# A change to a kernel

A Trainium2 kernel in Tile. Each change is traced through the code before it is run; then its result is given, and at the end why.

## The inputs

From the reference program:

~~~python
D_MODEL = 1024
BATCH = 1
SEQ = 512
DEPTH = 2
DEC_BATCH = 8
DEC_SEQ = 4
PAST_LEN = 4096
PAGE_SIZE = 128
N_BRANCH = 4
MIX_W = D_MODEL // N_BRANCH
POOL_WINDOWS = (2, 4, 8, 16)
POOL_GROUPS = len(POOL_WINDOWS)
POOL_GW = MIX_W // POOL_GROUPS
POOL_PAST = max(POOL_WINDOWS) - 1
RET_HEADS = 4
RET_DK = MIX_W // RET_HEADS
RET_DV = MIX_W // RET_HEADS
RET_CHUNK = 128
ROPE_BASE = 10000.0
SC_WIDTH = 3
RWKV_HEADS = 4
RWKV_HD = MIX_W // RWKV_HEADS
LORA_W = 64
LORA_A = 64
LORA_G = 128
RWKV_COLS = 3 * MIX_W + LORA_W + LORA_A + LORA_G
D_FF = 2816
FFN_WIDTH = 3
NORM_EPS = 1e-6
GN_EPS = 1e-6
RWKV_LN_EPS = 64e-5
L2_EPS = 1e-12
COL_POOL = 0
COL_RET = COL_POOL + MIX_W
COL_SC = COL_RET + 4 * MIX_W
COL_RWKV = COL_SC + 3 * MIX_W
COL_GATE = COL_RWKV + RWKV_COLS
IN_COLS = COL_GATE + N_BRANCH * D_MODEL
kernel_name = 'hybrid_pool_ret_sconv_rwkv7_step'
~~~

The reference program's inputs, by name, type and shape:

~~~text
x_prompt: float32 [1, 512, 1024]
x_sample: float32 [8, 4, 1024]
c_prompt: float32 [1, 1024]
c_sample: float32 [8, 1024]
state_pool: float32 [2, 8, 15, 256]
state_ret: float32 [2, 8, 4, 64, 64]
state_sconv: float32 [2, 8, 2, 256]
state_shift: float32 [2, 8, 1024]
state_wkv: float32 [2, 8, 4, 64, 64]
state_ffn: float32 [2, 8, 2, 5632]
w_ada: float32 [2, 1024, 6144]
b_ada: float32 [2, 6144]
norm1_g: float32 [2, 1024]
norm2_g: float32 [2, 1024]
w_in: float32 [2, 1024, 7168]
pool_w: float32 [2, 4, 64, 64]
pool_scale: float32 [2, 256]
sc_w: float32 [2, 3, 256]
rw_mu: float32 [2, 1024]
rw_w0: float32 [2, 256]
rw_w_lora: float32 [2, 64, 256]
rw_a0: float32 [2, 256]
rw_a_lora: float32 [2, 64, 256]
rw_g_lora: float32 [2, 128, 256]
rw_k_k: float32 [2, 256]
rw_k_a: float32 [2, 256]
rw_r_k: float32 [2, 4, 64]
rw_ln_g: float32 [2, 256]
rw_ln_b: float32 [2, 256]
w_br: float32 [2, 4, 256, 1024]
w_out: float32 [2, 1024, 1024]
w_up: float32 [2, 1024, 5632]
ffn_w: float32 [2, 3, 5632]
w_down: float32 [2, 2816, 1024]
final_g: float32 [1024]
~~~

## The kernel

This version passes the check below. Parts that the changes do not touch are left out, as marked.

~~~python
import math
from contextlib import ExitStack
import numpy as np
import concourse.bass as bass
import concourse.tile as tile
from concourse import mybir
from concourse._compat import with_exitstack
F32 = mybir.dt.float32
F32R = mybir.dt.float32r
AF = mybir.ActivationFunctionType
ALU = mybir.AluOpType
MUL, ADD, SUB, MAX = ALU.mult, ALU.add, ALU.subtract, ALU.max
D = 1024
SEQ = 512
NB = 8
DT = 4
TOK = SEQ + NB * DT
HALF = TOK // 2
PAST_LEN = 4096
D_FF = 2816
NU = 138
D_G, D_S, D_P = 15, 15, 15
KAPPA = -math.exp(-0.5)
RW_UNITS = [22, 23, 18, 19, 16, 17, 20, 21]
SC_UNITS = [10, 14, 12, 11, 15, 13]
PO_UNITS = [0, 1]
RET_UNITS = [2, 4, 6, 8, 3, 5, 7, 9]
FFN_PARTS = [(0, 8), (8, 12), (12, 16), (16, 22)]
C_IDENT, C_ONES, C_BONES, C_TRI, C_TRS, C_MSK, C_MSS, C_RETM, C_RETS, C_MST, C_BM, C_INVC, C_INVW, C_G512, C_G4, C_STK = (
    0, 128, 256, 416, 544, 576, 640, 704, 832, 864, 896, 904, 934, 936, 938, 384)
NCST = 940
P_G1, P_G2, P_BADA, P_PSC, P_SCW, P_MU, P_A0, P_KK, P_KA, P_RK, P_LNG, P_LNB, P_FFW, P_FG = (
    0, 8, 16, 64, 66, 72, 80, 82, 84, 86, 88, 90, 92, 224)
NPAR = 232
@with_exitstack
def tile_hybrid_step(ctx: ExitStack, tc: tile.TileContext, io: dict):
    nc = tc.nc
    V, S, G, PE = nc.vector, nc.scalar, nc.gpsimd, nc.tensor
    L = io["wst"].shape[0]
    cnt = [0]
    def nm(s):
        cnt[0] += 1
        return f"{s}_{cnt[0]}"
    base = ctx.enter_context(tc.tile_pool(name="base", bufs=1))
    parp = ctx.enter_context(tc.tile_pool(name="parp", bufs=2))
    t4p = ctx.enter_context(tc.tile_pool(name="t4p", bufs=14))
    zrp = ctx.enter_context(tc.tile_pool(name="zrp", bufs=10))
    zsp = ctx.enter_context(tc.tile_pool(name="zsp", bufs=5))
    wp = ctx.enter_context(tc.tile_pool(name="wp", bufs=4))
    drp = ctx.enter_context(tc.tile_pool(name="drp", bufs=2, space=bass.MemoryType.DRAM))
    psd = ctx.enter_context(tc.tile_pool(name="psd", bufs=3, space=bass.MemoryType.PSUM))
    psm = ctx.enter_context(tc.tile_pool(name="psm", bufs=5, space=bass.MemoryType.PSUM))
    def T4(dt=F32, w=(4, TOK)):
        return t4p.tile([128, *w], dt, tag="t4", name=nm("t4"))
    def ZR(n=562, dt=F32):
        return zrp.tile([128, n], dt, tag="zr", name=nm("zr"))
    def ZS(n):
        return zsp.tile([128, n], F32, tag="zs", name=nm("zs"))
    def PM():
        return psm.tile([128, 512], F32, tag="m", name=nm("pm"))
    def PD():
        return psd.tile([128, 512], F32, tag="d", name=nm("pd"))
    def smp(ap):
        return ap.rearrange("p (b t) -> p b t", t=DT)
    sc = base.tile([128, 8, 32], F32, name="sc")
    S.dma_start(sc, io["ct"])
    cst = base.tile([128, NCST], F32, name="cst")
    S.dma_start(cst[:, 0:C_TRI], io["cst"][:, 0:C_TRI])
    ident = cst[:, C_IDENT:C_IDENT + 128]
    ones = cst[:, C_ONES:C_ONES + 128]
    bones = cst[:, C_BONES:C_BONES + 128]
    eps = base.tile([128, 4], F32, name="eps")
    V.memset(eps[:, 3:4], 1e-6)
# ... lines 74 to 77 left out
    for l in range(L):
        pars.append(parp.tile([128, NPAR], F32, tag="par", name=nm("par")))
# ... lines 80 to 82 left out
    def extra_t4():
        t = T4(F32R, w=(2176,))
        return t[:, 0:1024], t[:, 1024:2048]
    order = [(l, u) for l in range(L) for u in range(NU)]
    wpos, held, subs, raw_q = [0], set(), {}, []
    def load_raw():
        l, u = order[wpos[0] + len(raw_q)]
        raw = wp.tile([128, 1024], F32, tag="raw", name=nm("raw"), bufs=3)
        nc.sync.dma_start(raw, io["wst"][l, u])
        raw_q.append((l, u, raw))
    def load_next(n=10):
        if not raw_q:
            load_raw()
        l, u, raw = raw_q.pop(0)
        wpos[0] += 1
        dst = extra_pools.get((l, u))
        if dst is None:
            hi = wp.tile([128, 1024], F32R, tag="whi", name=nm("whi"))
            lo = wp.tile([128, 1024], F32R, tag="wlo", name=nm("wlo"))
# ... lines 102 to 105 left out
        def sub():
            if subs.pop((l, u), None):
                (G if (l, u) in ((0, 1), (0, 2)) else V).tensor_tensor(out=lo, in0=raw, in1=hi, op=SUB)
        subs[(l, u)] = sub
        later(n, sub)
        wloaded[(l, u)] = (hi, lo)
    def fill():
        while wpos[0] < len(order):
            x = order[wpos[0]] in extra_pools
            if not x and len(held) == 4:
                break
            load_next()
            if x:
                break
    def done(l, u):
        held.discard((l, u))
        fill()
    def getw(l, u):
        while (l, u) not in wloaded:
            load_next()
        if (l, u) in subs:
            subs[(l, u)]()
        return wloaded[(l, u)]
    def mm3(ps, w, s, x, first, last):
        hi, lo = w
        a, b = hi[:, s * 128:(s + 1) * 128], lo[:, s * 128:(s + 1) * 128]
        xh, xl = x
        PE.matmul(ps, lhsT=a, rhs=xh, start=first, stop=False)
        PE.matmul(ps, lhsT=a, rhs=xl, start=False, stop=False)
        PE.matmul(ps, lhsT=b, rhs=xh, start=False, stop=last)
        nmm[0] += 3
        slot()
    nmm, gens, laters = [0], [], []
    def later(n, fn):
        laters.append((nmm[0] + n, fn))
    def flush(everything=True):
        while True:
            due = next((e for e in laters if everything or e[0] <= nmm[0]), None)
            if due is None:
                return
            laters.remove(due)
            due[1]()
    def spawn(g, after=0, slack=0, first=True):
        e = {"due": nmm[0] + abs(after), "pe": after >= 0, "g": g, "slack": slack, "tile": False, "first": first}
        gens.append(e)
        return e
    def step(e):
        with tc.high_priority() if e["first"] else ExitStack():
            d = next(e["g"], None)
        if d is None:
            gens.remove(e)
            return
        d, e["tile"], e["first"] = (*d, e["first"])[:3] if isinstance(d, tuple) else (d, False, e["first"])
        e["due"], e["pe"] = nmm[0] + abs(d), d >= 0
    def slot():
        flush(False)
        for e in [e for e in gens if not e["pe"] and nmm[0] >= e["due"]]:
            step(e)
        due = [e for e in gens if e["pe"] and nmm[0] >= e["due"]]
        urgent = [e for e in due if not e["slack"]]
        tiled = any(e["tile"] for e in urgent)
        for e in due:
            late = nmm[0] - e["due"]
            if tiled or late >= (1 if urgent else 4) * e["slack"]:
                step(e)
    def finish(e):
        flush()
        while e in gens:
            step(e)
            flush()
    HS = [(0, HALF), (HALF, TOK)]
    def unit(w, s0, xs, half):
        ps = PD()
        c0, c1 = HS[half]
        n = len(xs)
        for k, (xh, xl) in enumerate(xs):
            mm3(ps[:, :HALF], w, s0 + k, (xh[:, c0:c1], xl[:, c0:c1]), k == 0, k == n - 1)
        return ps
    sgc = ZR(256)
    S.activation(sgc, sc.rearrange("p k j -> p (k j)"), AF.Sigmoid)
    V.tensor_tensor(out=sc.rearrange("p k j -> p (k j)"), in0=sc.rearrange("p k j -> p (k j)"), in1=sgc, op=MUL)
    mods = [parp.tile([128, 48, 9], F32, tag="mod", name=nm("mod")) for _ in range(L)]
    scl = [parp.tile([128, 2, 8, 9], F32, tag="scl", name=nm("scl")) for _ in range(L)]
    def scales(l, secs, ks):
        m = mods[l].rearrange("p (s k) j -> p s k j", k=8)
        for i, (q, pg) in enumerate(((1, P_G1), (4, P_G2))):
            if q in secs:
                V.scalar_tensor_tensor(
                    out=scl[l][:, i, ks, :], in0=m[:, q, ks, :], scalar=1.0,
                    in1=pars[l][:, pg:pg + 8][:, ks].unsqueeze(2).broadcast_to([128, ks.stop - ks.start, 9]), op0=ADD, op1=MUL)
    def ada_first(k):
        ps = PM()
# ... lines 198 to 208 left out
        V.tensor_tensor(
            out=mods[0].rearrange("p (s k) j -> p s k j", k=8)[:, 0:2, k, :],
            in0=ps[:, 256:274].rearrange("p (s j) -> p s j", s=2),
            in1=pars[0][:, P_BADA:P_BADA + 16].rearrange("p (s k) -> p s k", k=8)[:, :, k:k + 1].broadcast_to([128, 2, 9]),
# ... lines 213 to 215 left out
    def ada(l, secs, ns, pair, load, gap):
        W = 256 * ns
        steps = [(q, k) for q in secs[::ns] for k in range(8)]
        nxt = [load(*x) for x in steps[:pair]]
        yield gap
        close = None
        for i in range(0, len(steps), pair):
            cur = nxt
            sec, k0 = steps[i]
            if k0 == 0:
                ps = PM()
            for k, raw in enumerate(cur, k0):
                for n in range(4):
                    PE.matmul(ps[32 * n:32 * n + 32, 0:W], lhsT=sc[:, k, :], rhs=raw[:, W * n:W * n + W],
                              start=(k == 0), stop=(k == 7))
            if close:
                close()
                close = None
            nxt = [load(*x) for x in steps[i + pair:i + 2 * pair]]
            if k0 + pair == 8:
                sb = ZR(W)
                S.copy(sb, ps[:, 0:W])
                def close(sec=sec, sb=sb):
                    pt = PM()
                    for q in range(2 * ns):
                        PE.transpose(pt[:, q * 128:(q + 1) * 128], sb[:, q * 128:(q + 1) * 128], ident)
                    V.tensor_tensor(
                        out=mods[l][:, 8 * sec:8 * sec + 8 * ns, :].rearrange("p (n q) j -> p n q j", q=2 * ns),
                        in0=pt[:, 0:W].rearrange("p (q n j) -> p n q j", q=2 * ns, n=4)[:, :, :, 0:9],
                        in1=pars[l][:, P_BADA + 8 * sec:P_BADA + 8 * sec + 8 * ns].rearrange("p (n q) -> p n q", q=2 * ns).unsqueeze(3)
                        .broadcast_to([128, 4, 2 * ns, 9]), op=ADD)
                    scales(l, range(sec, sec + ns), slice(0, 8))
            yield gap
        close()
    def ada_load(l, ns, wide):
        def f(sec, k):
            if wide:
                t = T4(w=(2176,))[:, 0:1024 * ns]
            else:
                t = wp.tile([128, 1024], F32, tag="raw", name=nm("raw"), bufs=3)
            nc.sync.dma_start(t.rearrange("p (s n) -> p s n", s=ns), io["wada"][l, sec:sec + ns, k].rearrange("s p n -> p s n"))
            return t
        return f
    def xk(xt, k):
        return xt[k // 4][:, k % 4, :]
    def sum_sq(acc, x, eng=V):
        sq = ZR(x.shape[1])
        S.activation(sq, x, AF.Square)
        if acc is None:
            return sq
        later(5, lambda: eng.tensor_tensor(out=acc, in0=acc, in1=sq, op=ADD))
        return acc
    def rstd_sqrt(acc):
        flush()
        ps = PM()
        PE.matmul(ps[:, 0:HALF], lhsT=ones, rhs=acc, start=True, stop=True)
        rs = ZR(HALF)
        S.activation(rs, ps[:, 0:HALF], AF.Sqrt, bias=EPS6)
        return rs
    def mod_prompt(u, k, half, sA, shA):
        npc = HALF if half == 0 else SEQ - HALF
        S.activation(u[:, :npc], u[:, :npc], AF.Identity, bias=shA[:, k, 0:1], scale=sA[:, k, 0:1])
    def mod_samples(u, k, half, sA, shA):
        if half == 1:
            us = smp(u[:, SEQ - HALF:HALF])
            V.tensor_tensor(out=us, in0=us, in1=sA[:, k, 1:9].unsqueeze(2).broadcast_to([128, NB, DT]), op=MUL)
            V.tensor_tensor(out=us, in0=us, in1=shA[:, k, 1:9].unsqueeze(2).broadcast_to([128, NB, DT]), op=ADD)
    def hilo_of(k, half, hh):
        c0, c1 = HS[half]
        return hh[k // 4][:, k % 4, c0:c1], hh[2 + k // 4][:, k % 4, c0:c1]
    def norm_half(xt, half, acc, sA, shA, hh):
        c0, c1 = HS[half]
        rs = rstd_sqrt(acc)
        yield -8
        V.reciprocal(rs, rs)
        yield -10
        us = {}
        for i in range(11):
            if i < 8:
                us[i] = ZR(HALF)
                V.tensor_tensor(out=us[i], in0=xk(xt, i)[:, c0:c1], in1=rs, op=MUL)
            if 0 <= i - 1 < 8:
                mod_samples(us[i - 1], i - 1, half, sA, shA)
                mod_prompt(us[i - 1], i - 1, half, sA, shA)
            if 0 <= i - 2 < 8:
                S.copy(hilo_of(i - 2, half, hh)[0], us[i - 2])
            if 0 <= i - 3:
                hi, lo = hilo_of(i - 3, half, hh)
                (V if half else G).tensor_tensor(out=lo, in0=us[i - 3], in1=hi, op=SUB)
            yield -9 if half == 0 else -6
    def norm_final(xt, half, acc):
        c0, c1 = HS[half]
        rs = rstd_sqrt(acc)
        V.reciprocal(rs, rs)
        yield -6
        for k in range(8):
            x = xk(xt, k)[:, c0:c1]
            if k % 4 == 3:
                S.activation(x, x, AF.Copy, scale=pars[0][:, P_FG + k:P_FG + k + 1])
                G.tensor_tensor(out=x, in0=x, in1=rs, op=MUL)
            else:
                V.scalar_tensor_tensor(out=x, in0=x, scalar=pars[0][:, P_FG + k:P_FG + k + 1], in1=rs, op0=MUL, op1=MUL)
            (nc.sync if k % 2 else S).dma_start(io["o_y"][:, k:k + 1, c0:c1], xt[k // 4][:, k % 4:k % 4 + 1, c0:c1])
            yield -6
    def both_halves(run, norm):
        ng = None
        for half in range(2):
            acc = None
            for m in range(8):
                acc = sum_sq(acc, run(m, half), G if half and m < 6 else V)
                fill()
            if ng:
                finish(ng)
            ng = spawn(norm(half, acc), 24, first=False)
        return ng
    def new_hh():
        return [T4(F32R) for _ in range(4)]
    def ops_of(hh):
        return [(hh[k // 4][:, k % 4, :], hh[2 + k // 4][:, k % 4, :]) for k in range(8)]
    def residual(xt, m, ps, half, gate):
        c0, c1 = HS[half]
        npc = HALF if half == 0 else SEQ - HALF
        x = xk(xt, m)
        with tc.high_priority():
            V.scalar_tensor_tensor(out=x[:, c0:c0 + npc], in0=ps[:, :npc], scalar=gate[:, m, 0:1], in1=x[:, c0:c0 + npc],
                                   op0=MUL, op1=ADD)
            if half == 1:
                t = ZS(32)
                V.tensor_tensor(out=smp(t), in0=smp(ps[:, npc:HALF]),
                                in1=gate[:, m, 1:9].unsqueeze(2).broadcast_to([128, NB, DT]), op=MUL)
        if half == 1:
            V.tensor_tensor(out=x[:, SEQ:TOK], in0=x[:, SEQ:TOK], in1=t, op=ADD)
        return x[:, c0:c1]
    def par_rows(par):
        return slice(64 * par, 64 * par + 64)
    def kv_rows(par):
        return slice(64, 128) if par == 0 else slice(0, 64)
    def b_rows(q, p):
        return slice(64 * (1 - q) + 32 * p, 64 * (1 - q) + 32 * p + 32)
    def k_rows(q, p):
        return b_rows(q, 1 - p)
    def a_cols(q):
        return slice(32 * q, 32 * q + 32)
    def r_cols(q):
        return a_cols(1 - q)
    def g_rows(q, p):
        return slice(64 * p + 32 * q, 64 * p + 32 * q + 32)
    def ln_bones(src_halves, n, scale, bias, out, floor=None):
        for c0, c1 in HS:
            ps = PM()
            PE.matmul(ps[:, :HALF], lhsT=bones, rhs=src_halves[:, c0:c1], start=True, stop=True)
            if floor is not None:
                V.tensor_scalar(out=out[:, c0:c1], in0=ps[:, :HALF], scalar1=floor, scalar2=None, op0=MAX)
                S.activation(out[:, c0:c1], out[:, c0:c1], AF.Ln, bias=ZERO)
            else:
                S.activation(out[:, c0:c1], ps[:, :HALF], AF.Ln, bias=bias, scale=scale)
    def exp_half(out):
        S.activation(out[:, 0:TOK], out[:, 0:TOK], AF.Exp, scale=-0.5)
    def split_hilo(src, hi, lo, n=6):
        S.copy(hi, src)
        later(n, lambda: V.tensor_tensor(out=lo, in0=src, in1=hi, op=SUB))
    def rwkv(l, za, zb, M, yD):
        par = pars[l]
# ... lines 379 to 387 left out
        for p in range(2):
            sq = ZR(TOK)
            S.activation(sq, za[:, 2 + p, :], AF.Square, scale=par[:, P_KK + p:P_KK + p + 1])
            sqs.append(sq)
        yield 36
        for T0 in (0, 2, 4):
# ... lines 394 to 408 left out
        for p in range(2):
            rs = ZR(TOK)
            ln_bones(sqs[p], TOK, None, None, rs, floor=1e-24)
            rss.append(rs)
        for rs in rss:
            exp_half(rs)
# ... lines 415 to 426 left out
        LG = [T4(w=(17, 2, 64)) for _ in range(2)]
        BK = T4(w=(17, 2, 64))
# ... lines 429 to 442 left out
        def products(T, e1):
# ... lines 444 to 447 left out
            E = e1[:, 0:2 * n].rearrange("p (q x) -> p q x", q=2)
# ... lines 449 to 478 left out
        for T in range(5):
# ... lines 480 to 508 left out
            if T == 3:
                scr1 = drp.tile([64, 32, 32], F32, tag="scr1", name=nm("scr1"))
# ... lines 511 to 519 left out
        for p in range(2):
            rk = ZR(TOK)
            V.tensor_tensor(out=rk, in0=zb[:, p, :], in1=za[:, 2 + p, :], op=MUL)
            rks.append(rk)
        yield 20
        psA2 = PM()
# ... lines 526 to 539 left out
        scr2 = drp.tile([64, 16, 2, 32], F32, tag="scr2", name=nm("scr2"))
        zaf = za.rearrange("p a b -> p (a b)")
        Nb = zaf[:, 0:1024].rearrange("p (s t) -> p s t", t=32)
        X = zaf[:, 1024:1536].rearrange("p (s t) -> p s t", t=32)
# ... lines 544 to 547 left out
        XT = T4(w=(17, 128))
# ... lines 549 to 562 left out
        def substitute(s):
            nq, m = s // 2 + 1, 31 - s
            V.tensor_tensor(out=tm[:, 0:nq, 0:m], in0=X[:, 0:nq, s:s + 1].broadcast_to([128, nq, m]),
                            in1=Nb[:, s:s + 1, s + 1:32].broadcast_to([128, nq, m]), op=MUL)
            V.tensor_tensor(out=X[:, 0:nq, s + 1:32], in0=X[:, 0:nq, s + 1:32], in1=tm[:, 0:nq, 0:m], op=ADD)
# ... lines 568 to 579 left out
        def values(t0):
            psV = PM()
            for p in range(2):
                PE.transpose(psV[:, 128 * p:128 * p + 128], zb[:, 2 + p, t0:t0 + 128], ident)
            vT = M["pool"].tile([128, 2, 2, 64], F32, tag="vt", name=nm("vt"), bufs=2)
            S.copy(vT.rearrange("r p q i -> r (p q i)"), psV[:, 0:256])
            return vT
        def newZ(blocks):
            Z = [M["pool"].tile([128, 2, 2, 64], F32, tag=f"z{q}", name=nm("z"), bufs=2) for q in range(2)]
            for q in range(2):
                for p in range(2):
                    G.memset(Z[q][b_rows(q, p), :, p, :], 0.0)
                    for c, (vT, j) in enumerate(blocks):
                        V.tensor_copy(Z[q][k_rows(q, p), c, p, :], vT[32 * j:32 * j + 32, p, q, :])
            return Z
        def g_out(psG):
            gs = M["pool"].tile([128, 64], F32, tag="gs", name=nm("gs"), bufs=2)
            for q in range(2):
                for p in range(2):
                    r = g_rows(q, p)
                    (V.tensor_copy if q else S.copy)(gs[r], psG[r, 128 * q + 64 * p:128 * q + 64 * p + 64])
            return gs
        def sa_of(ch, gs, Zc):
            psS = PM()
            PE.matmul(psS[:, 0:64], lhsT=XT[:, ch, :], rhs=gs, start=True, stop=True)
            for q in range(2):
                for p in range(2):
                    r = b_rows(q, p)
                    (V.tensor_copy if q else S.copy)(Zc[q][r, p, :], psS[r, 0:64])
        def cols(x):
            return x.rearrange("r p t -> r (p t)")
# ... lines 611 to 620 left out
        Z = newZ([(vT, 0), (vT, 1)])
# ... lines 622 to 627 left out
        for ch in range(16):
# ... lines 629 to 660 left out
            if ch < 15:
                Zt, cn = (Z, 1) if c % 2 == 0 else (Zn, 0)
                E = M["pool"].tile([128, 2, 64], F32, tag="pt", name=nm("pt"), bufs=2)
# ... lines 664 to 672 left out
            else:
                Pn = M["pool"].tile([128, 2, 64], F32, tag="pn", name=nm("pn"), bufs=1)
# ... lines 675 to 677 left out
            if c % 2:
                Z = Zn
# ... lines 680 to 758 left out
    def retention(l, p, rt, M, yB):
# ... lines 760 to 778 left out
        for ps in pss:
            sm = ZR(512)
            V.tensor_tensor(out=sm.rearrange("j (T i) -> j T i", T=4), in0=ps.rearrange("j (T i) -> j T i", T=4),
                            in1=cst[:, C_RETM:C_RETM + 128].unsqueeze(1).broadcast_to([128, 4, 128]), op=MUL)
            sms.append(sm)
        yield 46, True
        ps = PM()
# ... lines 786 to 844 left out
        S.activation(S0, S0, AF.Copy, scale=cst[:, C_G4 + p:C_G4 + p + 1])
# ... lines 846 to 853 left out
        if p == 0:
            yB.append(T4(F32R))
        split_hilo(o, yB[0][:, 2 * p, :], yB[0][:, 2 * p + 1, :])
    def retentions(l, rts, M, yB):
        while not (M.get("ret0") and M.get("scan_done")):
            yield -6
        yield 18, True
        yield from retention(l, 0, rts[0], M, yB)
        while not M.get("ret1"):
            yield -6
        yield 18, True
        yield from retention(l, 1, rts[1], M, yB)
    def pad_evac(fn, dst, ps, half, pad):
        with tc.high_priority():
            if half == 0:
                fn(dst[:, pad:pad + HALF], ps[:, :HALF], slice(0, HALF))
            else:
                n = SEQ - HALF
                fn(dst[:, pad + HALF:pad + SEQ], ps[:, :n], slice(HALF, SEQ))
                d = dst[:, pad + SEQ:pad + SEQ + NB * (pad + DT)].rearrange("p (b t) -> p b t", b=NB)
                fn(d[:, :, pad:pad + DT], smp(ps[:, n:HALF]), None)
    def first_units(k):
        if k == 0:
            flush()
        xh, xl = hh[k // 4][:, k % 4, :], hh[2 + k // 4][:, k % 4, :]
        for half in range(2):
            c0, c1 = HS[half]
            for i in range(3):
                mm3(ps0[half][i][:, :HALF], wloaded[(0, i)], k, (xh[:, c0:c1], xl[:, c0:c1]), k == 0, k == 7)
    xs_dram = drp.tile([128, 8, TOK], F32, tag="xs", name="xs")
    xt = [T4(), T4()]
    for i in range(4):
        nc.sync.dma_start(xt[i // 2][:, 2 * (i % 2):2 * (i % 2) + 2], io["xT"][:, 2 * i:2 * i + 2])
    raws = []
    def raw_first(k):
        raws.append(T4(w=(2176,)))
        nc.sync.dma_start(raws[k][:, 0:2048], io["wada0"][k])
    for k in range(3):
# ... lines 892 to 895 left out
    for k in range(3, 4):
        raw_first(k)
    acc = None
    for k in range(8):
        acc = sum_sq(acc, xk(xt, k))
    flush()
    afs = [ada_first(k) for k in range(8)]
    rss = [rstd_sqrt(acc[:, c0:c1]) for c0, c1 in HS]
    for rs in rss:
        V.reciprocal(rs, rs)
    next(afs[0])
    hh = new_hh()
    ps0 = [[PD() for _ in range(3)], [PM() for _ in range(3)]]
    xh0 = [[xk(xt, k)[:, c0:c1] for c0, c1 in HS] for k in range(8)]
    def normed(k):
        for x, rs in zip(xh0[k], rss):
            V.tensor_tensor(out=x, in0=x, in1=rs, op=MUL)
    normed(0)
    for k in range(8):
# ... lines 915 to 921 left out
        for half in (1, 0):
            mod_samples(xh0[k][half], k, half, scl[0][:, 0], mods[0][:, 0:8, :])
            mod_prompt(xh0[k][half], k, half, scl[0][:, 0], mods[0][:, 0:8, :])
        if k < 7:
            normed(k + 1)
        for half in range(2):
# ... lines 928 to 939 left out
    for l in range(L):
        par = pars[l]
        mod = mods[l]
        mctx = ExitStack()
        mp = mctx.enter_context(tc.tile_pool(name=f"mix{l}", bufs=1, reuse_waits="tile"))
        M = {"pool": mp}
        ld = nc.sync if l == 0 else G
        M["lora"] = mp.tile([128, 768], F32, name=nm("lora"))
        ld.dma_start(M["lora"], io["lora"][l])
        pw = mp.tile([128, 2, 128], F32, name=nm("pw"))
        ld.dma_start(pw, io["poolw"][l])
        sinv = mp.tile([128, 3, 32], F32, name=nm("sinv"))
        M["sinv"] = [sinv[:, i] for i in range(3)]
        M["dec"] = mp.tile([128, 2, 24], F32, name=nm("dec"))
        M["oma"] = mp.tile([128, 2], F32, name=nm("oma"))
        M["rkb"] = mp.tile([128, 2, 128], F32, name=nm("rkb"))
        M["nkk"] = mp.tile([128, 2], F32, name=nm("nkk"))
        G.tensor_scalar(out=M["nkk"], in0=par[:, P_KK:P_KK + 2], scalar1=-1.0, scalar2=None, op0=MUL)
        omm = mp.tile([128, 8], F32, name=nm("omm"))
        spo = mp.tile([128, 2, NB, 15], F32, name=nm("spo"))
        ld.dma_start(spo, io["s_pool"][l])
        ssc = mp.tile([128, 2, NB, 2], F32, name=nm("ssc"))
        ld.dma_start(ssc, io["s_sc"][l])
        ssh = mp.tile([128, 8, NB], F32, name=nm("ssh"))
        ld.dma_start(ssh, io["s_shift"][l])
        osh = mp.tile([128, 8, 9], F32, name=nm("osh"))
        osc = mp.tile([128, 2, 9, 2], F32, name=nm("osc"))
        opo = mp.tile([128, 2, 9, 15], F32, name=nm("opo"))
# ... lines 968 to 975 left out
        def evac_rw(i, ps, half):
# ... lines 977 to 985 left out
            if half == 1:
                G.tensor_copy(osh[:, i, :], zt[:, SEQ:SEQ + 33:4])
                G.tensor_copy(zt[:, SEQ:SEQ + 32:4], ssh[:, i, :])
                later(0 if i == 7 else 6, lambda: V.scalar_tensor_tensor(
                    out=zt_[:, sl, :], in0=zt[:, 0:TOK], scalar=par[:, P_MU + i:P_MU + i + 1], in1=zt_[:, sl, :],
                    op0=MUL, op1=ADD))
# ... lines 992 to 1001 left out
        else:
            for i in (4, 5):
                extra_pools[(l, i)] = extra_t4
            for half in range(2):
                for i in range(6):
                    evac_rw(i, unit(getw(l, i), 0, hops, half), half)
                    if half:
                        done(l, i)
                    else:
                        fill()
                finish(ng)
            nfirst = 6
        for i in range(nfirst, 8):
            w = getw(l, i)
            for half in range(2):
                evac_rw(i, unit(w, 0, hops, half), half)
# ... lines 1018 to 1025 left out
        scs = {}
        def conv3(u, wcol, n=5):
            cv = ZR(560)
            S.activation(cv, u[:, 0:560], AF.Copy, scale=wcol(0))
            def rest():
                V.scalar_tensor_tensor(out=cv, in0=u[:, 1:561], scalar=wcol(1), in1=cv, op0=MUL, op1=ADD)
                V.scalar_tensor_tensor(out=cv, in0=u[:, 2:562], scalar=wcol(2), in1=cv, op0=MUL, op1=ADD)
            later(n, rest)
            return cv
        for j, uid in enumerate(SC_UNITS):
            w = getw(l, ui)
            p = uid % 2
            kind = ("C", "B", "h")[(uid - 10) // 2]
            for half in range(2):
# ... lines 1040 to 1046 left out
                elif kind == "h":
# ... lines 1048 to 1051 left out
                    C = scs["C"]
                    def fn(o, i, sl):
                        cin = C[:, sl] if sl is not None else smp(C[:, SEQ:TOK])
                        V.tensor_tensor(out=o, in0=i, in1=cin, op=MUL)
                    pad_evac(fn, scs["u"], ps, half, 2)
                    if half == 1:
                        u = scs["u"]
                        G.tensor_copy(osc[:, p], u[:, 512:562].rearrange("p (x t) -> p x t", t=2)[:, 0:25:3, :])
                        scs["cv"] = conv3(u, lambda t: par[:, P_SCW + 2 * t + p:P_SCW + 2 * t + p + 1])
                else:
                    cv = scs["cv"]
# ... lines 1063 to 1065 left out
                    if half == 1:
# ... lines 1067 to 1073 left out
                        def lows(p=p, cv=cv, ys=ys):
                            V.tensor_tensor(out=yC[:, 2 * p + 1, 0:SEQ], in0=cv[:, 0:SEQ], in1=yC[:, 2 * p, 0:SEQ], op=SUB)
                            V.tensor_tensor(out=yC[:, 2 * p + 1, SEQ:TOK], in0=ys, in1=yC[:, 2 * p, SEQ:TOK], op=SUB)
                        later(8, lows)
                        if p == 1:
                            G.dma_start(io["o_sc"][l], osc)
            done(l, ui)
            ui += 1
        acc = []
        mix = None
        def gates(ys, first, last, hooks=()):
# ... lines 1085 to 1087 left out
            def project(m, wb, wu, gss):
                y = ys()
                yops = [(y[:, 0, :], y[:, 1, :]), (y[:, 2, :], y[:, 3, :])]
                if first and m % 4 == 0:
                    acc.append(T4())
                a = acc[m // 4][:, m % 4, :]
                for half in range(2):
                    c0, c1 = HS[half]
# ... lines 1096 to 1101 left out
                    if last:
                        later(4, lambda a=a[:, c0:c1], hl=hilo_of(m, half, mix): split_hilo(a, *hl))
                if m % 4 == 3:
                    done(l, wu)
            todo = []
            lag = max(1, len(hooks))
            for m in range(8):
                if m % 4 == 0:
                    wb, wu = getw(l, ui), ui
                    ui += 1
                w = getw(l, ui)
                ui += 1
                gss = []
                for half in range(2):
                    ps = unit(w, 0, hops, half)
                    gs = ZR(HALF)
                    with tc.high_priority():
                        S.activation(gs, ps[:, :HALF], AF.Sigmoid)
                    gss.append(gs)
                done(l, ui - 1)
                if m < len(hooks):
                    hooks[m]()
                if m >= lag:
                    while todo:
                        project(*todo.pop(0))
                todo.append((m, wb, wu, gss))
            project(*todo.pop())
        gates(lambda: yC, True, False)
        yA = T4(F32R)
        mms = []
        for p, uid in enumerate(PO_UNITS):
            w = getw(l, ui)
            ui += 1
            pu = T4(w=(2176,))
# ... lines 1136 to 1138 left out
            for half in range(2):
                ps = unit(w, 0, hops, half)
                pad_evac(lambda o, i, sl: S.copy(o, i), u, ps, half, 15)
            done(l, ui - 1)
            G.tensor_copy(opo[:, p], u[:, 508:679].rearrange("p (b t) -> p b t", t=19)[:, :, 4:19])
            lo, al = slice(64, 128), slice(0, 128)
            adds = [(al, b2, u, 1), (lo if p == 0 else al, b4, b2, 2)] + ([(al, b2, b4, 4), (lo, b4, b2, 8)] if p else [])
            need = 0
            for i, (rows, o, x, sh) in enumerate(adds):
                need += sh
                later(6 + 8 * i, lambda rows=rows, o=o, x=x, sh=sh, f=need: V.tensor_tensor(
                    out=o[rows, f:679], in0=x[rows, f:679], in1=x[rows, f - sh:679 - sh], op=ADD))
            mm = ZR(TOK)
            def means(q, p=p, u=u, f=(b2, b4), mm=mm):
                r, f = par_rows(q), f[q]
                fs = f[r, 527:679].rearrange("p (b t) -> p b t", b=NB)[:, :, 15:19]
                us = u[r, 527:679].rearrange("p (b t) -> p b t", b=NB)[:, :, 15:19]
                iw = cst[r, C_INVW + p:C_INVW + p + 1]
                V.scalar_tensor_tensor(out=mm[r, 0:SEQ], in0=f[r, 15:527], scalar=iw, in1=u[r, 15:527], op0=MUL, op1=SUB)
                V.scalar_tensor_tensor(out=smp(mm[r, SEQ:TOK]), in0=fs, scalar=iw, in1=us, op0=MUL, op1=SUB)
                V.tensor_tensor(out=mm[r, 0:15], in0=f[r, 15:30], in1=cst[r, C_INVC + 15 * p:C_INVC + 15 * p + 15], op=MUL)
                V.tensor_tensor(out=mm[r, 0:15], in0=mm[r, 0:15], in1=u[r, 15:30], op=SUB)
            for q in range(2):
                later(6 + 8 * len(adds) + 8 * q, lambda q=q, f=means: f(q))
            mms.append(mm)
        G.dma_start(io["o_pool"][l], opo)
        def pool_linear(p):
            flush()
            ya = ZR(TOK)
            for half in range(2):
                c0, c1 = HS[half]
                ps = PM()
                PE.matmul(ps[:, :HALF], lhsT=pw[:, p, :], rhs=mms[p][:, c0:c1], start=True, stop=True)
                S.activation(ya[:, c0:c1], ps[:, :HALF], AF.Copy, scale=par[:, P_PSC + p:P_PSC + p + 1])
            split_hilo(ya, yA[:, 2 * p, :], yA[:, 2 * p + 1, :])
        gates(lambda: yA, False, False, [lambda: pool_linear(0), lambda: pool_linear(1)])
        rts = {}
        rets = spawn(retentions(l, rts, M, yB), -6)
        for j, uid in enumerate(RET_UNITS):
            p, kind = j // 4, j % 4
            w = getw(l, ui)
            ui += 1
            if kind == 0:
# ... lines 1182 to 1200 left out
            if kind < 2:
                for blk in range(4):
                    G.dma_start(qs[32 * blk:32 * blk + 32, :], qn[32 * (blk ^ 1):32 * (blk ^ 1) + 32, :])
                later(36, lambda qn=qn, t=tb[0]: V.tensor_tensor(out=qn, in0=qn, in1=t, op=MUL))
                later(36, lambda qs=qs, t=tb[1]: G.tensor_tensor(out=qs, in0=qs, in1=t, op=MUL))
                later(52, lambda o=rt[:, kind, :], qn=qn, qs=qs: V.tensor_tensor(out=o, in0=qn, in1=qs, op=ADD))
            done(l, ui - 1)
            if kind == 3:
                flush()
                M[f"ret{p}"] = True
        gates(lambda: yD[0], False, False, [lambda: None, lambda: finish(rw)])
        gates(lambda: yB[0], False, True, [lambda: None, lambda: finish(rets)])
        if l == 0:
            finish(ada0)
        mctx.close()
        wctx = ExitStack()
        wop = wctx.enter_context(tc.tile_pool(name=f"wo{l}", bufs=1, reuse_waits="tile"))
        def extra():
            return (wop.tile([128, 1024], F32R, name=nm("woh")), wop.tile([128, 1024], F32R, name=nm("wol")))
        for i in range(4):
            extra_pools[(l, ui + 4 + i)] = extra if i < 2 else extra_t4
        xt = [T4(), T4()]
        for i in range(2):
            nc.sync.dma_start(xt[i], xsrc[:, 4 * i:4 * i + 4])
        mops = ops_of(mix)
        hh = new_hh()
        o0, ui = ui, ui + 8
        def run_out(m, half):
            x = residual(xt, m, unit(getw(l, o0 + m), 0, mops, half), half, mod[:, 16:24, :])
            if half == 1:
                done(l, o0 + m)
            return x
        ng = both_halves(run_out, lambda half, acc: norm_half(xt, half, acc, scl[l][:, 1], mod[:, 24:32, :], hh))
        wctx.close()
        fctx = ExitStack()
        fp = fctx.enter_context(tc.tile_pool(name=f"ffn{l}", bufs=1, reuse_waits="tile"))
        sff = fp.tile([128, 44, NB, 2], F32, name=nm("sff"))
        G.dma_start(sff, io["s_ffn"][l])
        off = fp.tile([128, 44, 9, 2], F32, name=nm("off"))
        hops = ops_of(hh)
        if l + 1 < L:
            ada5 = spawn(ada(l, [5], 1, 2, ada_load(l, 1, True), 48), -60)
        upads = {}
        acts = {}
        def evac_up(j, s, ps, half):
            if half == 0:
                u = ZR(562)
                upads[(j, s)] = u
                G.memset(u[:, 0:2], 0.0)
                G.tensor_copy(u[:, 514:562].rearrange("p (b t) -> p b t", b=NB)[:, :, 0:2], sff[:, 22 * s + j])
            u = upads[(j, s)]
            pad_evac(lambda o, i, sl: S.copy(o, i), u, ps, half, 2)
            if half == 1:
                G.tensor_copy(off[:, 22 * s + j], u[:, 512:562].rearrange("p (x t) -> p x t", t=2)[:, 0:25:3, :])
        def finish_up(j):
            cvs = []
            for s in range(2):
                wc = P_FFW + 3 * (22 * s + j)
                cvs.append(conv3(upads.pop((j, s)), lambda t, wc=wc: par[:, wc + t:wc + t + 1], 16 + 14 * s))
            if j % 2 == 0:
                acts[j // 2] = T4(F32R)
            a = acts[j // 2]
            later(34, lambda: S.activation(cvs[0], cvs[0], AF.Silu))
            def product():
                pr = ZR(TOK)
                V.tensor_tensor(out=pr[:, 0:SEQ], in0=cvs[0][:, 0:SEQ], in1=cvs[1][:, 0:SEQ], op=MUL)
                sv = [cv[:, 512:560].rearrange("p (b t) -> p b t", t=6)[:, :, 2:6] for cv in cvs]
                V.tensor_tensor(out=smp(pr[:, SEQ:TOK]), in0=sv[0], in1=sv[1], op=MUL)
                later(8, lambda: split_hilo(pr, a[:, 2 * (j % 2), :], a[:, 2 * (j % 2) + 1, :]))
            later(46, product)
        def up_pairs(js, first=False):
            nonlocal ui
            if first:
                for half in range(2):
                    for i, j in enumerate(js):
                        for s in range(2):
                            evac_up(j, s, unit(getw(l, ui + 2 * i + s), 0, hops, half), half)
                            if half:
                                done(l, ui + 2 * i + s)
                            else:
                                fill()
                        if half:
                            finish_up(j)
                    finish(ng)
                ui += 2 * len(js)
                return
            for j in js:
                for s in range(2):
                    w = getw(l, ui)
                    ui += 1
                    for half in range(2):
                        evac_up(j, s, unit(w, 0, hops, half), half)
                    done(l, ui - 1)
                finish_up(j)
        def down(part):
            nonlocal ui
            k0, k1 = FFN_PARTS[part]
            K = k1 - k0
            aops = [(acts[k // 2][:, 2 * (k % 2), :], acts[k // 2][:, 2 * (k % 2) + 1, :]) for k in range(k0, k1)]
            base_u = ui
            ui += K
            def run(m, half):
                ps = PD()
                c0, c1 = HS[half]
                for k in range(K):
                    ti = m * K + k
                    w = getw(l, base_u + ti // 8)
                    xh, xl = aops[k]
                    mm3(ps[:, :HALF], w, ti % 8, (xh[:, c0:c1], xl[:, c0:c1]), k == 0, k == K - 1)
                x = residual(xt, m, ps, half, mod[:, 40:48, :])
                if half == 1:
                    for i in range(m * K // 8, (m + 1) * K // 8):
                        done(l, base_u + i)
                return x
            if part == 3:
                return run
            for m in range(8):
                for half in range(2):
                    run(m, half)
        for i in (4, 5):
            extra_pools[(l, ui + i)] = extra_t4
        up_pairs([0, 1, 2], True)
        up_pairs(range(3, 10))
        if l + 1 < L:
            finish(ada5)
            ada_next = spawn(ada(l + 1, range(6), 2, 2, ada_load(l + 1, 2, True), 60), -12)
        down(0)
        up_pairs(range(10, 14))
        down(1)
        up_pairs(range(14, 22))
        G.dma_start(io["o_ffn"][l], off)
        down(2)
        if l + 1 < L:
            finish(ada_next)
        for i in range(4, FFN_PARTS[3][1] - FFN_PARTS[3][0]):
            extra_pools[(l, ui + i)] = extra_t4
        if l + 1 < L:
            nxt = new_hh()
            ng = both_halves(
                down(3), lambda half, acc: norm_half(xt, half, acc, scl[l + 1][:, 0], mods[l + 1][:, 0:8, :], nxt))
            for i in range(2):
                nc.sync.dma_start(xs_dram[:, 4 * i:4 * i + 4], xt[i])
            xsrc = xs_dram
            hh = nxt
        else:
            finish(both_halves(down(3), lambda half, acc: norm_final(xt, half, acc)))
        fctx.close()
def _constants():
    c = np.zeros((128, NCST), np.float32)
    i = np.arange(128)
    r = np.arange(128) % 32
    c[:, C_IDENT:C_IDENT + 128] = np.eye(128)
    c[:, C_ONES:C_ONES + 128] = 1.0 / 1024
    c[:, C_BONES:C_BONES + 128] = (i[:, None] // 64 == i[None, :] // 64)
    same = (i[:, None] // 32 == i[None, :] // 32)
    c[:, C_TRI:C_TRI + 128] = KAPPA * (same & (i[:, None] <= i[None, :]))
    j = np.arange(32)
    same4 = (j[:, None] // 4 == j[None, :] // 4)
    c[:32, C_TRS:C_TRS + 32] = KAPPA * (same4 & (j[:, None] <= j[None, :]))
    c[:, C_MSK:C_MSK + 32] = r[:, None] < j[None, :]
    c[:, C_MSK + 32:C_MSK + 64] = r[:, None] <= j[None, :]
    s4 = (r[:, None] // 4 == j[None, :] // 4)
    c[:, C_MSS:C_MSS + 32] = s4 & (r[:, None] < j[None, :])
    c[:, C_MSS + 32:C_MSS + 64] = s4 & (r[:, None] <= j[None, :])
    for o in (C_MSK, C_MSS):
        c[0:64, o:o + 64] = np.roll(c[0:64, o:o + 64], 32, axis=1)
    c[:, C_RETM:C_RETM + 128] = i[:, None] <= i[None, :]
    c[:, C_RETS:C_RETS + 32] = s4 & (r[:, None] <= j[None, :])
    c[:, C_MST:C_MST + 32] = s4 & (r[:, None] > j[None, :])
    c[:, C_BM:C_BM + 8] = (r[:, None] // 4 == np.arange(8)[None, :])
    w = np.array([[2, 8], [4, 16]])[i // 64]
    for p in range(2):
        c[:, C_INVC + 15 * p:C_INVC + 15 * p + 15] = 1.0 / np.minimum(w[:, p:p + 1], np.arange(15)[None, :] + 1)
    c[:, C_INVW:C_INVW + 2] = 1.0 / w
    h = np.arange(4, dtype=np.float64)
    lg = np.log1p(-(2.0 ** (-5.0 - h)))
    for p in range(2):
        hp = 2 * p + i // 64
        c[:, C_G512 + p] = np.exp(lg[hp] * SEQ)
        c[:, C_G4 + p] = np.exp(lg[hp] * DT)
    c[:, C_STK:C_STK + 32] = r[:, None] == np.arange(32)[None, :]
    xinit = np.zeros((128, 16, 32), np.float32)
    for par in range(2):
        for q in range(16):
            xinit[64 * par:64 * par + 64, q, 2 * q + par] = 1.0
    half = 32
    inv = np.float32(10000.0) ** (-np.arange(half, dtype=np.float32) / np.float32(half))
    pos = np.concatenate([np.arange(SEQ), np.tile(PAST_LEN + np.arange(DT), NB)]).astype(np.float32)
    idx = np.concatenate([np.arange(SEQ), np.tile(np.arange(DT), NB)]).astype(np.float64)
    ang = (pos[None, :] * inv.astype(np.float32)[:, None]).astype(np.float32).astype(np.float64)
    cosv, sinv = np.cos(ang), np.sin(ang)
    d = i % 64
    cos = cosv[d % 32]
    sin = np.where(d[:, None] < 32, -1.0, 1.0) * sinv[d % 32]
    rope = np.zeros((4, 128, 2, TOK), np.float32)
    for p in range(2):
        g = lg[2 * p + i // 64][:, None]
        dq = np.exp(g * (idx + 1.0)[None, :])
        dk = np.exp(-g * (idx + 1.0)[None, :]) * 64.0 ** -0.5
        for kind, dd in ((0, dq), (1, dk)):
            rope[2 * kind + p, :, 0] = cos * dd
            rope[2 * kind + p, :, 1] = sin * dd
    return c, xinit, rope
def _tiles(w):
    k, m = w.shape
    return w.reshape(k // 128, 128, m // 128, 128).transpose(2, 0, 1, 3)
def _units(t):
    t = t.reshape(-1, 8, 128, 128)
    return t.transpose(0, 2, 1, 3).reshape(-1, 128, 1024)
def _stream(w_in, w_br, w_out, w_up, w_down):
    ti = _tiles(w_in)
    tb = [_tiles(w_br[n]) for n in range(4)]
    out = [_units(ti[RW_UNITS + SC_UNITS])]
    def branch(n):
        for h in range(0, 8, 4):
            out.append(_units(np.ascontiguousarray(tb[n][h:h + 4])))
            out.append(_units(ti[24 + 8 * n + h:28 + 8 * n + h]))
    branch(2)
    out.append(_units(ti[PO_UNITS]))
    branch(0)
    out.append(_units(ti[RET_UNITS]))
    branch(3)
    branch(1)
    out.append(_units(_tiles(w_out)))
    tu = _tiles(w_up)
    td = _tiles(w_down)
    def up(a, b):
        out.append(_units(tu[[x for j in range(a, b) for x in (j, 22 + j)]]))
    def down(part):
        a, b = FFN_PARTS[part]
        out.append(_units(np.ascontiguousarray(td[:, a:b])))
    up(0, 10)
    down(0)
    up(10, 14)
    down(1)
    up(14, 22)
    down(2)
    down(3)
    return np.concatenate(out, 0)
def _cols(v, n):
    return v.reshape(n, 128).T
def _pack(a):
    L = a["w_in"].shape[0]
    f = np.float32
    x = np.concatenate([a["x_prompt"].reshape(SEQ, D), a["x_sample"].reshape(NB * DT, D)], 0)
    io = {"xT": np.ascontiguousarray(x.T.reshape(8, 128, TOK).transpose(1, 0, 2))}
    ct = np.zeros((128, 8, 32), f)
    ct[:, :, 0] = _cols(a["c_prompt"][0], 8)
    for b in range(NB):
        ct[:, :, 1 + b] = _cols(a["c_sample"][b], 8)
    io["ct"] = ct
    io["wst"] = np.stack([_stream(a["w_in"][l], a["w_br"][l], a["w_out"][l], a["w_up"][l], a["w_down"][l]) for l in range(L)])
    io["wada"] = np.ascontiguousarray(a["w_ada"].reshape(L, 8, 128, 6, 1024).transpose(0, 3, 1, 2, 4))
    io["wada0"] = np.ascontiguousarray(
        a["w_ada"][0].reshape(8, 128, 6, 8, 128)[:, :, 0:2].transpose(3, 1, 2, 0, 4)).reshape(8, 128, 2048)
    par = np.zeros((L, 128, NPAR), f)
    lora = np.zeros((L, 128, 768), f)
    poolw = np.zeros((L, 128, 2, 128), f)
    rwt = [u - 16 for u in RW_UNITS]
    for l in range(L):
        par[l, :, P_G1:P_G1 + 8] = _cols(a["norm1_g"][l], 8)
        par[l, :, P_G2:P_G2 + 8] = _cols(a["norm2_g"][l], 8)
        par[l, :, P_BADA:P_BADA + 48] = _cols(a["b_ada"][l], 48)
        par[l, :, P_PSC:P_PSC + 2] = _cols(a["pool_scale"][l], 2)
        for t in range(3):
            par[l, :, P_SCW + 2 * t:P_SCW + 2 * t + 2] = _cols(a["sc_w"][l, t], 2)
            par[l, :, P_FFW + t:P_FFW + 132:3] = _cols(a["ffn_w"][l, t], 44)
        par[l, :, P_MU:P_MU + 8] = _cols(a["rw_mu"][l], 8)[:, rwt]
        for off, key in ((P_A0, "rw_a0"), (P_KK, "rw_k_k"), (P_KA, "rw_k_a"), (P_LNG, "rw_ln_g"), (P_LNB, "rw_ln_b")):
            par[l, :, off:off + 2] = _cols(a[key][l], 2)
        par[l, :, P_RK:P_RK + 2] = _cols(a["rw_r_k"][l].reshape(256), 2)
        par[l, :, P_FG:P_FG + 8] = _cols(a["final_g"], 8)
        lora[l, 0:64, 0:256] = a["rw_w_lora"][l]
        lora[l, 64, 0:256] = a["rw_w0"][l]
        lora[l, 64:128, 256:512] = a["rw_a_lora"][l]
        lora[l, :, 512:768] = a["rw_g_lora"][l]
        for g in range(4):
            q = 64 * (g % 2)
            poolw[l, q:q + 64, g // 2, q:q + 64] = a["pool_w"][l, g]
    io["par"], io["lora"], io["poolw"] = par, lora, poolw
    io["s_pool"] = np.ascontiguousarray(a["state_pool"].reshape(L, NB, 15, 2, 128).transpose(0, 4, 3, 1, 2))
    io["s_sc"] = np.ascontiguousarray(a["state_sconv"].reshape(L, NB, 2, 2, 128).transpose(0, 4, 3, 1, 2))
    io["s_shift"] = np.ascontiguousarray(a["state_shift"].reshape(L, NB, 8, 128).transpose(0, 3, 2, 1)[:, :, rwt])
# ... lines 1484 to 1490 left out
def _outs(L):
    return {"o_y": (128, 8, TOK), "o_pool": (L, 128, 2, 9, 15), "o_ret_p": (L, 128, 2, 64), "o_ret_s": (L, 128, 2, 512),
            "o_sc": (L, 128, 2, 9, 2), "o_shift": (L, 128, 8, 9), "o_wkv_p": (L, 128, 2, 64), "o_wkv_s": (L, 128, 2, 512),
            "o_ffn": (L, 128, 44, 9, 2)}
# ... lines 1495 to 1509 left out
def kernel(**inputs):
# ... lines 1511 to 1513 left out
    L = a["w_in"].shape[0]
# ... lines 1515 to 1517 left out
    for name, v in arrays.items():
        feed[f"in_{name}"] = np.ascontiguousarray(v)
        io[name] = nc.dram_tensor(f"in_{name}", v.shape, mybir.dt.from_np(v.dtype), kind="ExternalInput").ap()
    outs = _outs(L)
    for name, shape in outs.items():
        io[name] = nc.dram_tensor(name, shape, F32, kind="ExternalOutput").ap()
# ... lines 1524 to 1529 left out
~~~

## The check

Each version is built for the chip and then run in the instruction-level simulator with its race detector on. The run must end, and the outputs must be finite and agree with the reference within bounds. A version can fail by a data race, a semaphore race, a deadlock, NaN or inf, wrong values, a read of memory that it has not written, or a refusal by the build. The simulator fills memory that was never written with NaN and refuses most reads of bytes that still belong to an earlier tile. Tile gives a tile its slot at its first write; tiles of one tag take their slots in the order in which the code first writes them, while other ready work may be reordered; a deadlock over slots is found when the kernel is built.

## Change 1, to the kernel above

~~~diff
--- before.py
+++ after.py
@@ -25,7 +25,7 @@
 SC_UNITS = [10, 14, 12, 11, 15, 13]
 PO_UNITS = [0, 1]
 RET_UNITS = [2, 4, 6, 8, 3, 5, 7, 9]
-FFN_PARTS = [(0, 8), (8, 12), (12, 16), (16, 22)]
+FFN_PARTS = [(0, 8), (8, 14), (14, 22)]
 C_IDENT, C_ONES, C_BONES, C_TRI, C_TRS, C_MSK, C_MSS, C_RETM, C_RETS, C_MST, C_BM, C_INVC, C_INVW, C_G512, C_G4, C_STK = (
     0, 128, 256, 416, 544, 576, 640, 704, 832, 864, 896, 904, 934, 936, 938, 384)
 NCST = 940
@@ -1312,7 +1312,7 @@
                     for i in range(m * K // 8, (m + 1) * K // 8):
                         done(l, base_u + i)
                 return x
-            if part == 3:
+            if part == 2:
                 return run
             for m in range(8):
                 for half in range(2):
@@ -1325,25 +1325,24 @@
             finish(ada5)
             ada_next = spawn(ada(l + 1, range(6), 2, 2, ada_load(l + 1, 2, True), 60), -12)
         down(0)
-        up_pairs(range(10, 14))
+        up_pairs(range(10, 16))
         down(1)
-        up_pairs(range(14, 22))
+        up_pairs(range(16, 22))
         G.dma_start(io["o_ffn"][l], off)
-        down(2)
         if l + 1 < L:
             finish(ada_next)
-        for i in range(4, FFN_PARTS[3][1] - FFN_PARTS[3][0]):
+        for i in range(4, FFN_PARTS[2][1] - FFN_PARTS[2][0]):
             extra_pools[(l, ui + i)] = extra_t4
         if l + 1 < L:
             nxt = new_hh()
             ng = both_halves(
-                down(3), lambda half, acc: norm_half(xt, half, acc, scl[l + 1][:, 0], mods[l + 1][:, 0:8, :], nxt))
+                down(2), lambda half, acc: norm_half(xt, half, acc, scl[l + 1][:, 0], mods[l + 1][:, 0:8, :], nxt))
             for i in range(2):
                 nc.sync.dma_start(xs_dram[:, 4 * i:4 * i + 4], xt[i])
             xsrc = xs_dram
             hh = nxt
         else:
-            finish(both_halves(down(3), lambda half, acc: norm_final(xt, half, acc)))
+            finish(both_halves(down(2), lambda half, acc: norm_final(xt, half, acc)))
         fctx.close()
 def _constants():
     c = np.zeros((128, NCST), np.float32)
@@ -1431,11 +1430,10 @@
         out.append(_units(np.ascontiguousarray(td[:, a:b])))
     up(0, 10)
     down(0)
-    up(10, 14)
+    up(10, 16)
     down(1)
-    up(14, 22)
+    up(16, 22)
     down(2)
-    down(3)
     return np.concatenate(out, 0)
 def _cols(v, n):
     return v.reshape(n, 128).T
~~~

### Trace

1. The hunks in order.
- `FFN_PARTS` goes from four parts (8, 4, 4, 6 k-tiles) to three (8, 6, 8). It drives `K`, `aops`, and the unit count per part.
- `if part == 3` becomes `if part == 2`: the part returned as a closure for `both_halves`.
- `up_pairs(range(10, 14))` and `(14, 22)` become `(10, 16)` and `(16, 22)`. The inline `down(2)` goes, with its 8 × 2 PSUM "d" tiles and residuals.
- The extras loop now uses `FFN_PARTS[2]`, so it registers i = 4..7: four "t4" tiles instead of two.
- `down(3)` becomes `down(2)` in both branches.
- `_stream`: the weight stream is regrouped to match.

2. Does the stream still match the consumer? Up and down units are emitted as up 0–10 (20 units), down 8 × 8 / 8 = 8, up 10–16 (12), down 8 × 6 / 8 = 6, up 16–22 (12), down 8 × 8 / 8 = 8. That totals 44 up and 22 down, and the old down count was 8+4+4+6 = 22, so `NU = 138` stays right. In the kernel `ui += K` adds 8, 6, 8. For down(1), `ti = m * K + k`: m=0 gives 0..5 (unit 0), m=1 gives 6..11 (units 0, 1), m=7 gives 42..47 (unit 5). `_units` groups the same m-major order. Indices agree.

3. Are units released at the right trip? `range(m * K // 8, (m + 1) * K // 8)` with K=6: m=0 is empty; m=1 frees unit 0 after ti=11; m=3 is (2, 3), after ti=23, the end of unit 2; m=7 frees unit 5. With K=8, m frees unit m. No unit is dropped before its last read.

4. Does the last part hold all its weights across both halves? `both_halves` runs m=0..7 for half 0 before half 1, and `done` fires only at half 1, so eight units are live. Four sit in whi/wlo (`len(held) == 4` stops `fill`), and units `ui+4..ui+7` go to `extra_t4`. At registration the stream cannot have passed `ui+4`: after the last up unit is done, `fill` stops at four held. `fill` in the half-0 loop loads one extra per m. The body that adds to `held` is partly left out (load_next), but the count 4 + 4 = 8 matches.

5. Do the 14 "t4" slots suffice? Taking liveness in code order:
- down(0): xt 2, hh 4, acts 0..4, and ada 2 = 13, as before. Ada's `nxt` tiles are loaded after the `cur` matmuls were issued.
- up(10, 16): acts 4..7 gives 2+4+4+2 = 12.
- up(16, 22): act 7 left from before plus 8, 9, 10 gives 2+4+4 = 10.
- last part, l=0: xt 2, acts 7..10 are 4, extras 4, `nxt = new_hh()` 4 = 14. The ada tiles have ended, and the old hh had its last read in the up units. Exactly full, no overflow. For l=1 there is no new hh, so 10.
No slot cycle appears here.

6. Are act tiles complete when matmuls reading them are issued? The writes are deferred. `finish_up(j)` calls `conv3` with n = 16 and 30, then `later(34, ...)` Silu, `later(46, product)`, inside it `later(8, ... split_hilo(...))`, whose low part is `later(n=6)`. So the hi part of j is emitted about 54 matmuls after `finish_up(j)`, the lo part about 60. One j of up work is 2 units × 2 halves × 8 × 3 = 96 matmuls.
- down(0) reads j ≤ 7 after j=9: 192 matmuls of distance. Fine.
- down(1) now reads j = 8..13 after j=15: again 192. Fine.
- The last part now reads k = 14..21 directly after `finish_up(21)`. Previously the inline down(2), 8 × 2 × 4 × 3 = 192 matmuls, stood between, and it has been removed.

7. Does anything flush in between for l=0? `if l + 1 < L: finish(ada_next)`: `finish` begins with `flush()`, everything=True, which loops until `laters` is empty, nested entries included. All of j=21 is emitted before run(0, 0). Layer 0 closes.

8. And for l=1, with DEPTH = 2? The condition is false, so no `finish`. After `finish_up(21)` come `G.dma_start(io["o_ffn"][l], off)`, the registration loop, and `both_halves(down(2), ...)`. `down(2)` only builds `aops` and returns `run`. `run(0, 0)` calls `getw`, which runs only the weight `subs`. No call there flushes everything.
By hand, with nmm = N at `finish_up(21)`: j=21 has conv rest due at N+16 and N+30, Silu at N+34, product at N+46. In run(0, 0), k=0 takes N to N+3, k=6 to N+21. k=7 is then issued, reading `aops[7]` = `acts[10][:, 2, :]` and `acts[10][:, 3, :]`. `slot()` calls `flush(False)`, which at N+21 has run only the first conv rest. The product is not yet emitted, let alone the split.

9. Could those bytes have been written otherwise? `acts[10] = T4(F32R)` is created at j=20. Its columns 0 and 1 come from j=20's split, emitted about 60 matmuls after `finish_up(20)`, so before k=6. Columns 2 and 3 have only j=21's split as writer, emitted later in run(m ≥ 1). Tile orders accesses by emission, so the late write becomes a write after these reads, not a source for them. run(0, 0), and the end of run(1, 0) (k=7 at N+45), both read the slice unwritten: run(1, 0) k=7 too precedes N+46. run(2, 0) k=7 is issued at N+69, after the split.

10. What is in those bytes? The slot was used by an earlier t4 tile, and this tile has not written columns 2 and 3. The read is of another tile's leftover, or of never-written memory. The simulator refuses it. Because the gap is in emission order, no schedule repairs it.

11. Other places: `acts[k // 2]` keys exist for all of 14..21; PSUM use per run is one "d" tile of 272 columns with 24 accumulating matmuls, within one bank; `off` is complete before its DMA in code order. Nothing further.

12. Weighing: weights, indices and slots fit, exactly 14 in layer 0. The certain fault is in the last layer, where the removed down(2) was the delay that let j=21's deferred chain be emitted. The forecast is a refused read of unwritten or stale act bytes at the first m of the last down part; wrong values or NaN would be only its consequence.

Verdict before the run: it reads memory that it has not written, or goes out of bounds (chance of passing: 4 in 100).

### Result

The version read memory that it had not written, or went out of bounds.

~~~text
RuntimeError: Attempt to read data for sbuf tensor t4_2739_21774 (id: 1799) accessed memory that's potentially conflicting with
  - t4_2401_18658 (line 54, id: 1557)
~~~

## Trying a fix

Steps 8 to 10 found this fault. The read tile `t4_2739_21774` (id 1799) is likely `acts[10]` in layer 1, and `t4_2401_18658` (id 1557, allocated at line 54) is the earlier tile still owning its bytes. The repair must emit j=21's split before `run(0, 0)` reads it.

~~~diff
--- before.py
+++ after.py
@@ -1332,4 +1332,6 @@
         if l + 1 < L:
             finish(ada_next)
+        else:
+            flush()
         for i in range(4, FFN_PARTS[2][1] - FFN_PARTS[2][0]):
             extra_pools[(l, ui + i)] = extra_t4
~~~

`flush()` empties `laters`, nested entries included, so both halves of j=21's split are emitted before any matmul of the last part. Layer 0 already does this through `finish(ada_next)`. No tile is added; layer 1 holds 2 + 4 + 4 = 10 "t4" tiles there. The remaining risk is layer 0's exactly full 14 slots, or a left-out line, but the build already passed slot allocation with this change, so success is likely. Chance of passing: 91 in 100.

The patched version passed the check.

The run confirms the cure: `else: flush()` puts the j=21 writes ahead of the last part's reads, and change 1 stays whole; the patched version was not run on a chip. It gives up the staggering: the conv, Silu, product and split, with any weight `subs` still queued, are emitted back to back. An unconditional `flush()` before `if l + 1 < L:` would also do. The "likely" tile identities rest on printed lines but were not confirmed.

## Why change 1 failed

The rule, from the check and the message: most reads of a tile's bytes are refused unless they are written under that tile first, and a write emitted after a read does not order that read. Before change 1, the 192 matmuls of inline `down(2)` stood between `finish_up(21)` and the first read of columns 2 and 3 of `acts[10]`, long enough for the deferred chain in both layers.

A chip would be harmed (not run): the matmul is emitted before the write, so no wait protects it, and `x` accumulates stale products.

The trace in hindsight. The forecast before the run was right. Step 8 decided it, with steps 6, 7 and 9 holding on recount: 96 matmuls per j, 192 removed, layer 0 cleared by the flush, reads at N+21, N+45 and N+69. Step 6's "about" 54 and 60 become N+57 and N+63, since slots come every three matmuls, still before N+69. The result settles step 10's alternative: another tile's leftover, not never-written memory. Step 4 leans on the omitted part of `load_next` for `held`; its match of four and four to eight units is supported by the patched version, which passed with the same loading code.

To carry over. When a block of matmuls is removed from a kernel that emits producers by matmul count, recount the distance from the last deferred write to its first reader in every branch, especially the last layer where a flushing `finish` is skipped.
